# A change to a kernel

A Trainium2 kernel in raw Bass. Each change is traced through the code before it is run; then its result is given, and at the end why.

## The inputs

From the reference program:

~~~python
D_MODEL = 1024
BATCH = 1
SEQ = 1024
DEPTH = 1
GRID_W = 64
CTX_LEN = 256
HEAD_DIM = 64
DIFF_HEADS = 4
DIFF_V_DIM = 2 * HEAD_DIM
GQA_HEADS = 8
GQA_KV_HEADS = 2
MIX_WIDTH = DIFF_HEADS * DIFF_V_DIM + GQA_HEADS * HEAD_DIM
IN_SIZES = (DIFF_HEADS * 2 * HEAD_DIM, DIFF_HEADS * 2 * HEAD_DIM, DIFF_HEADS * DIFF_V_DIM,
            GQA_HEADS * HEAD_DIM, GQA_KV_HEADS * HEAD_DIM, GQA_KV_HEADS * HEAD_DIM)
IN_WIDTH = sum(IN_SIZES)
ROPE_THETA = 10000.0
Q_BLOCK = 128
N_EXPERTS = 64
N_GROUPS = 8
TOPK_GROUPS = 4
TOP_K = 8
EXPERT_DIM = 256
SHARED_DIM = 256
ROUTED_SCALE = 2.5
EXPERT_BLOCK = 256
N_MOD = 6
EPS = 1e-6
kernel_name = "hybrid_diffattn_gqa_moe_dit_block"
_drawn_inputs = setup_inputs
def setup_inputs(seed: int = 0) -> dict:
    key = jax.random.key(seed)
    ks = jax.random.split(key, 32)
    f32 = jnp.float32
    def nrm(k, shape, scale):
        return jax.random.normal(k, shape, f32) * scale
    def gain(k, shape):
        return 1.0 + 0.1 * jax.random.normal(k, shape, f32)
    L, D = DEPTH, D_MODEL
    return {
        "x": nrm(ks[0], (BATCH, SEQ, D), 1.0),
        "c": nrm(ks[1], (BATCH, D), 1.0),
        "ctx": nrm(ks[2], (BATCH, CTX_LEN, D), 1.0),
        "c_ctx": nrm(ks[3], (D,), 1.0),
        "w_mod": nrm(ks[4], (L, D, N_MOD * D), D ** -0.5),
        "b_mod": nrm(ks[5], (L, N_MOD * D), 0.02),
        "g_pre_mix": gain(ks[6], (L, D)),
        "g_post_mix": gain(ks[7], (L, D)),
        "w_in": nrm(ks[8], (L, D, IN_WIDTH), D ** -0.5),
        "q_norm_g": gain(ks[9], (L, HEAD_DIM)),
        "k_norm_g": gain(ks[10], (L, HEAD_DIM)),
        "lambda_q1": nrm(ks[11], (L, HEAD_DIM), 0.1),
        "lambda_k1": nrm(ks[12], (L, HEAD_DIM), 0.1),
        "lambda_q2": nrm(ks[13], (L, HEAD_DIM), 0.1),
        "lambda_k2": nrm(ks[14], (L, HEAD_DIM), 0.1),
        "subln_g": gain(ks[15], (L, DIFF_V_DIM)),
        "w_out": nrm(ks[16], (L, MIX_WIDTH, D), MIX_WIDTH ** -0.5),
        "g_pre_ffn": gain(ks[17], (L, D)),
        "g_post_ffn": gain(ks[18], (L, D)),
        "w_router": nrm(ks[19], (L, D, N_EXPERTS), D ** -0.5),
        "router_bias": nrm(ks[20], (L, N_EXPERTS), 0.01),
        "w_exp_gate": nrm(ks[21], (L, N_EXPERTS, D, EXPERT_DIM), D ** -0.5),
        "w_exp_up": nrm(ks[22], (L, N_EXPERTS, D, EXPERT_DIM), D ** -0.5),
        "w_exp_down": nrm(ks[23], (L, N_EXPERTS, EXPERT_DIM, D), EXPERT_DIM ** -0.5),
        "w_sh_gate": nrm(ks[24], (L, D, SHARED_DIM), D ** -0.5),
        "w_sh_up": nrm(ks[25], (L, D, SHARED_DIM), D ** -0.5),
        "w_sh_down": nrm(ks[26], (L, SHARED_DIM, D), SHARED_DIM ** -0.5),
    }
def setup_inputs(seed=0):
    import zlib
    import numpy as np
    out = dict(_drawn_inputs(seed))
    spreads = {}
    factors = {}
    for name, (base, spread) in spreads.items():
        noise = np.random.default_rng([zlib.crc32(name.encode()), seed]).standard_normal(out[name].shape)
        drawn = base * np.exp(spread * noise) if base else spread * noise
        out[name] = __import__('jax').numpy.asarray(drawn.astype(out[name].dtype))
    for name, factor in factors.items():
        out[name] = (out[name] * factor).astype(out[name].dtype)
    return out
~~~

## The kernel

This version passes the check below. Parts that the changes do not touch are left out, as marked.

~~~python
import math
from contextlib import ExitStack
import numpy as np
import concourse.bass as bass
from concourse import mybir
F32 = mybir.dt.float32
F32R = mybir.dt.float32r
BF16 = mybir.dt.bfloat16
I32 = mybir.dt.int32
U32 = mybir.dt.uint32
ALU = mybir.AluOpType
ACT = mybir.ActivationFunctionType
AX = mybir.AxisListType
P = 128
D = 1024
KD = D // P
SEQ, CTX = 1024, 256
NT, NC = SEQ // P, CTX // P
KT_N = NT + NC
KEYS = SEQ + CTX
HD = 64
DH, GH, GKV = 4, 8, 2
NP = 8
NH = 2 * NP
QKW = 1664
# ... lines 26 to 28 left out
E, FE = 64, 256
NG, TOPG, TOPK = 8, 4, 8
GRID_W = 64
ROUTED_SCALE = 2.5
LAM_INIT = 0.8 - 0.6 * math.exp(-0.3 * 0)
EPS = 1e-6
BIG = 1e30
DIFF_V = 2 * HD
# ... lines 37 to 39 left out
SCALE = HD ** -0.5
class Build:
    def __init__(self, nc):
        self.nc = nc
    def sb(self, st, name, shape, dt=F32):
        return st.enter_context(self.nc.sbuf_tensor(name, shape, dt))
    def pb(self, st, name, shape, dt=F32):
        return st.enter_context(self.nc.psum_tensor(name, shape, dt))
    def sem(self, st, name):
        return st.enter_context(self.nc.semaphore(name))
def chain(eng, s, start=0):
    n = [0]
    def step(ins):
        n[0] += 1
        ins.then_inc(s, 1)
        eng.wait_ge(s, start + n[0])
    step.n = n
    return step
A1, B1, A1C, B1C = range(4)
A2, B2, G1, G2 = range(4)
# ... lines 60 to 66 stand in the diff
    with ExitStack() as ph:
        ring = b.sb(ph, "w_mod_ring", [P, SL, KD, SW])
        cs = b.sb(ph, "c_cols", [P, 2, KD])
        sg = b.sb(ph, "c_sig", [P, 2, KD])
        silu = b.sb(ph, "c_silu", [P, KD, 2])
        mrow = b.sb(ph, "mod_row", [2, 6, D])
        brow = b.sb(ph, "b_mod_row", [2, 6 * D])
        grow = b.sb(ph, "gain_row", [2, 4, D])
        lamv = b.sb(ph, "lambda_vecs", [P, 4, HD])
# ... lines 76 to 78 left out
        s_c = b.sem(ph, "c_loaded")
        s_small = b.sem(ph, "small_loaded")
        s_slab = [b.sem(ph, f"slab_loaded{u}") for u in range(SL)]
        s_exp = b.sem(ph, "m_exp")
# ... lines 83 to 89 left out
        s_dve = b.sem(ph, "m_dve")
# ... lines 91 to 95 left out
        def _(pool):
# ... lines 97 to 99 left out
        def _(sp):
# ... lines 101 to 138 left out
        def _(dve):
# ... lines 140 to 153 left out
            def bias(first, last):
                with dve.Fori(first, last) as i:
                    for u in range(SL):
                        dve.wait_ge(s_prod, i * SL + u + 1)
                        at = i * (SL * SW) + u * SW
# ... lines 159 to 161 left out
            nc.vector.scalar_tensor_tensor(mrow[:, 1], mrow[:, 1], 1.0, grow[:, 0], ALU.add, ALU.mult).then_inc(s_rows, 1)
# ... lines 163 to 165 left out
            nc.vector.tensor_tensor(mrow[:, 5], mrow[:, 5], grow[:, 3], ALU.mult).then_inc(s_rows, 1)
        @block.tensor
        def _(pe):
            pe.wait_ge(s_silu, 1)
            with pe.Fori(0, NS // SL) as i:
                for u in range(SL):
                    pe.wait_ge(s_slab[u], i * 16 + 16)
                    if u == 0:
                        with pe.If(i > 0):
                            pe.wait_ge(s_row, i * SL)
                            pe.nop()
# ... lines 177 to 183 stand in the diff
        kT = b.sb(ph, "kT", [P, 5, KEYS])
        xt = [b.sb(ph, f"x_tile{u}", [P, D]) for u in range(2)]
        hT = [b.sb(ph, f"hT{u}", [P, KD, P]) for u in range(2)]
        qk = b.sb(ph, "qk_rows", [P, QKW])
        t1 = b.sb(ph, "rope_a", [P, QKW])
        t2 = b.sb(ph, "rope_b", [P, QKW])
        rt = [b.sb(ph, f"rope_table{u}", [P, 2, HD]) for u in range(2)]
        junk = b.sb(ph, "square_out", [P, D], BF16)
# ... lines 192 to 196 left out
        psT = b.pb(ph, "ps_transpose", [P, 3, 512])
# ... lines 198 to 214 left out
        s_dve = b.sem(ph, "p_dve")
# ... lines 216 to 229 left out
        def _(sp):
            for u in range(2):
                sp.dma_start(xt[u][:], xa[u * P:(u + 1) * P, :]).then_inc(s_x[u], 16)
# ... lines 233 to 239 stand in the diff
                    sp.dma_start(qT_d[ds(i * 2 + u, 1), :, :, h].rearrange("o p j n -> (o p) j n"),
                                 qTs[h * HD:(h + 1) * HD]).then_inc(s_qd, 16)
            def turn(i, first=False):
                for u in range(2):
                    sp.wait_ge(s_T, i * NGR + (HG[u] + 2))
                    sp.dma_start(xt[u][:], xa[ds(i * (2 * P) + (2 + u) * P, P), :]).then_inc(s_x[u], 16)
                    if not first:
                        store(i - 1, u)
                for u in range(2):
                    sp.wait_ge(s_rope, i * 2 + (u + 1))
                    sp.dma_start(rt[u][:], rope[ds(i * (2 * P) + (2 + u) * P, P)]).then_inc(s_rt[u], 16)
# ... lines 251 to 254 left out
            for t in (TURNS - 2, TURNS - 1):
                for u in range(2):
                    store(t, u)
                cols = slice(0, done) if t == TURNS - 2 else slice(done, KEYS)
# ... lines 259 to 262 left out
        def _(act):
# ... lines 264 to 349 left out
        def _(dve):
            HEAD, STEPS = 3, 2 * (1 + 6 + 1)
# ... lines 352 to 357 left out
            def rotary(step, u, i):
# ... lines 359 to 367 left out
                for at, nh, gain, hs in normed:
                    X = qk[:, at:at + nh * HD].rearrange("p (h d) -> p h d", d=HD)
                    J = t2[:, at:at + nh * HD].rearrange("p (h d) -> p h d", d=HD)
# ... lines 371 to 412 left out
        def _(pe):
# ... lines 414 to 451 left out
            pe.wait_ge(s_win, KD * 16)
            turn(0, True)
            with pe.Fori(1, TURNS) as i:
                turn(i)
            t_qk(TURNS - 1, 0)
            t_qk(TURNS - 1, 1)
# ... lines 458 to 713 stand in the diff
        w_o = b.sb(ph, "w_out_sb", [P, KD, D])
        w_r = b.sb(ph, "w_router_sb", [P, KD, E])
        w_g = b.sb(ph, "w_shared_gu", [P, KD, 2 * FE])
        w_d = b.sb(ph, "w_shared_down", [P, 2, D])
        bias = b.sb(ph, "router_bias_row", [P, E])
        ot = [b.sb(ph, f"o_in{u}", [P, D]) for u in range(2)]
        xr = [b.sb(ph, f"x_in{u}", [P, D]) for u in range(2)]
        oT = [b.sb(ph, f"oT{u}", [P, KD, P]) for u in range(2)]
# ... lines 722 to 730 left out
        ms = b.sb(ph, "mean_squares", [P, 2, 8])
# ... lines 732 to 735 left out
        psT = b.pb(ph, "ps_t", [P, 2, 512])
# ... lines 737 to 739 left out
        S = {n: b.sem(ph, "r_" + n) for n in (
            "weights", "T", "Te", "proj", "sqP", "rs1", "x1", "sqX", "rs2", "h2", "logit", "expR", "gu", "expG",
            "act", "down", "yout", "routed", "h2_stored", "y_stored", "dve", "pool", "hold", "carry", "const")}
        s_o = [b.sem(ph, f"o_loaded{u}") for u in range(2)]
# ... lines 744 to 748 left out
        NW = 5
        @block.sync
        def _(sp):
# ... lines 752 to 757 stand in the diff
            with sp.Fori(0, TURNS - 1) as i:
                for u in range(2):
                    sp.wait_ge(S["T"], i * GR + (GO[u] + 2))
                    sp.dma_start(ot[u][:], o_d[ds(i * (2 * P) + (2 + u) * P, P), :]).then_inc(s_o[u], 16)
                    sp.wait_ge(S["x1"], i * 2 + (u + 1))
                    sp.dma_start(xr[u][:], a["tokens"][ds(i * (2 * P) + (CTX + (2 + u) * P), P), :]).then_inc(s_xr[u], 16)
            sp.wait_ge(S["const"], 48)
        @block.gpsimd
        def _(pool):
            with pool.Fori(0, TURNS) as i:
                for u in range(2):
                    m = ms[:, u]
                    pool.wait_ge(S["sqP"], i * 4 + (2 * u + 2))
                    nc.gpsimd.tensor_tensor(m[:, 2:3], m[:, 0:1], m[:, 1:2], ALU.add).then_inc(S["pool"], 1)
# ... lines 772 to 790 left out
        def _(act):
            for h in range(2):
                cols = slice(h * 512, (h + 1) * 512)
# ... lines 794 to 816 left out
                def exps(u):
                    act.wait_ge(S["logit"], i * 2 + (u + 1))
                    act.activation(sc[:, u], psR[:, 0:E], ACT.Exp, scale=-1.0).then_inc(S["expR"], 1)
                    act.wait_ge(S["gu"], i * 2 + (u + 1))
                    act.activation(ga[u][:], psG[:, 0:FE], ACT.Exp, scale=-1.0).then_inc(S["expG"], 1)
# ... lines 822 to 843 left out
        def _(dve):
# ... lines 845 to 849 left out
            with dve.Fori(0, TURNS) as i:
# ... lines 851 to 857 left out
                    nc.vector.tensor_tensor(X, tmp[:], xr[u][:], ALU.add).then_inc(S["x1"], 1)
# ... lines 859 to 871 left out
                def route(u):
# ... lines 873 to 903 left out
                    EN = entry[:, ds(i * 2 + u, 1)].rearrange("p o e c -> p (o e) c")
# ... lines 905 to 982 left out
        s_dve = b.sem(ph, "t_dve")
# ... lines 984 to 1081 left out
        S = {n: b.sem(ph, "e_" + n) for n in (
            "oh", "pieces", "piecesout", "tok", "xT", "hT", "gu", "exp", "act", "aTp",
            "aH", "aL", "dh", "dl", "dn", "y0", "y1", "target", "scat", "scatok", "landed", "dve", "carry", "zeroed")}
# ... lines 1085 to 1308 left out
def final(b, a, rows, mhalf, x1, y_d, out):
    nc = b.nc
    with ExitStack() as ph:
        yt = b.sb(ph, "y_tiles", [P, NT, D])
        junk = b.sb(ph, "f_square", [P, 2, D], BF16)
        ms = b.sb(ph, "f_mean", [P, 3, NT])
# ... lines 1315 to 1318 left out
        s_o = b.sem(ph, "f_out")
        s_dve = b.sem(ph, "f_dve")
# ... lines 1321 to 1323 left out
        def _(sp):
# ... lines 1325 to 1331 left out
        def _(act):
# ... lines 1333 to 1338 left out
        def _(pool):
# ... lines 1340 to 1345 left out
        def _(dve):
            step = chain(dve, s_dve)
            for t in range(NT):
                dve.wait_ge(s_rs, t + 1)
                step(nc.vector.scalar_tensor_tensor(yt[:, t], yt[:, t], ms[:, 2, t:t + 1], rows[:, G2], ALU.mult, ALU.mult))
                nc.vector.tensor_tensor(yt[:, t], yt[:, t], x1[:, t], ALU.add).then_inc(s_o, 1)
def ds(start, size):
    return bass.ds(start, size)
def program(nc, a, out):
    b = Build(nc)
    qT_d = nc.dram_tensor("qT_scratch", [KT_N, HD, NP, 2, P], F32).ap()
    kT_d = nc.dram_tensor("kT_scratch", [5, P, KEYS], F32).ap()
    mod_d = nc.dram_tensor("mod_scratch", [2, 6, D], F32).ap()
    o_d = nc.dram_tensor("o_scratch", [SEQ, D], F32).ap()
    h2_d = nc.dram_tensor("h2_scratch", [SEQ, D], F32).ap()
# ... lines 1361 to 1367 stand in the diff
        s_rows2 = b.sem(top, "later_rows_loaded")
        with ExitStack() as kv:
# ... lines 1370 to 1386 stand in the diff
        experts(b, a, ident, part, count, entry, rank, tab, h2_d, y_d)
        final(b, a, rows, mhalf, x1, y_d, out)
def rope_table():
    n = HD // 4
    inv = np.float32(10000.0) ** (-np.arange(n, dtype=np.float32) / np.float32(n))
    row = np.repeat(np.arange(SEQ // GRID_W), GRID_W).astype(np.float32)[:, None] * inv
    col = np.tile(np.arange(GRID_W), SEQ // GRID_W).astype(np.float32)[:, None] * inv
    t = np.zeros((KEYS, 2, HD), np.float32)
# ... lines 1395 to 1419 left out
~~~

## The check

Each version is built for the chip and then run in the instruction-level simulator with its race detector on. The run must end, and the outputs must be finite and agree with the reference within bounds. A version can fail by a data race, a semaphore race, a deadlock, NaN or inf, wrong values, a read of memory that it has not written, or a refusal by the build. The simulator fills memory that was never written with NaN and refuses most reads of bytes that still belong to an earlier tile.

## Change 1, to the kernel above

~~~diff
--- before.py
+++ after.py
@@ -60,7 +60,7 @@
 def spread(eng, mod_d, dst, table, s_):
     for r, (who, src) in enumerate(table):
         eng.dma_start(dst[:, r], mod_d[who:who + 1, src, :].broadcast_to([P, D])).then_inc(s_, 16)
-def modulation(b, a, ident, rows1, rows, nlam, mhalf, w_in, s_win, mod_d):
+def modulation(b, a, ident, rows1, nlam, mhalf, w_in, s_win, mod_d):
     nc = b.nc
     SL, SW = 4, 256
     NS = 6 * D // SW
@@ -177,7 +177,7 @@
                     for k in range(KD):
                         last = nc.tensor.matmul(ps[0:2, u, 0:SW], silu[:, k], ring[:, u, k], start=(k == 0), stop=(k == KD - 1))
                     last.then_inc(s_prod, 1)
-def projections(b, a, ident, rows, later_rows, s_rows2, mod_d, mhalf, w_in, s_win, vv, qT_d, kT_d):
+def projections(b, a, ident, rows, mhalf, w_in, s_win, vv, qT_d, kT_d):
     nc = b.nc
     TURNS = KT_N // 2
     with ExitStack() as ph:
@@ -233,7 +233,6 @@
                 sp.dma_start(rt[u][:], rope[u * P:(u + 1) * P]).then_inc(s_rt[u], 16)
             sp.dma_start(gq[:], a["q_norm_g"].broadcast_to([P, HD])).then_inc(s_gain, 16)
             sp.dma_start(gk[:], a["k_norm_g"].broadcast_to([P, HD])).then_inc(s_gain, 16)
-            spread(sp, mod_d, later_rows, [(0, 4), (0, 3), (0, 2), (0, 5)], s_rows2)
             def store(i, u):
                 sp.wait_ge(s_Te, first_qk(i, u) + 4)
                 for h in range(2):
@@ -458,256 +457,425 @@
 def attention(b, a, ident, nlam, mhalf, vv, qT_d, kT_d, o_d):
     nc = b.nc
     NKH = 10
-    KORDER = [8, 9, 0, 1, 2, 3, 4, 5, 6, 7]
-    NAD = 4
-    CW = [(0, 512), (512, 512), (1024, 256)]
-    def pair(k):
-        return (k // 2 + DH) % NP
+    QB = 4
+    KEEP = 4
+    units = []
+    for qb in range(SEQ // (QB * P)):
+        units += [("d", qb, p) for p in range(DH)]
+        units += [("g", qb * QB + t, h) for t in range(QB) for h in range(GKV)]
+    NU = len(units)
+    def n_steps(u):
+        return 4 if units[u][0] == "d" else 2
+    first = [sum(n_steps(v) for v in range(u)) for u in range(NU + 1)]
+    NS = first[NU]
+    n_low = [sum(KT_N for v in range(u) if units[v][0] == "g") for u in range(NU + 1)]
+    n_diff = [sum(1 for v in range(u) if units[v][0] == "d") for u in range(NU + 1)]
+    n_mix = [sum(4 for v in range(u) if units[v][0] == "d") for u in range(NU + 1)]
+    MID = {"d": {1: 1, 3: 2, 6: 3}, "g": {4: 1}}
+    def kv_head(u, row):
+        kind, _, p = units[u]
+        return 2 * p + row if kind == "d" else 2 * DH + p
+    def q_cols(u, i, row):
+        at = row * 512 + i * P if units[u][0] == "d" else (2 * i + row) * P
+        return slice(at, at + P)
+    def q_width(u):
+        return 1024 if units[u][0] == "d" else 512
+    def slots(u, i):
+        return (i, None) if units[u][0] == "d" else (2 * i, 2 * i + 1)
     with ExitStack() as ph:
-        qd = b.sb(ph, "q_twice", [P, 2, NP * P])
-        q2 = b.sb(ph, "q_high_low", [P, 2, NP * P], F32R)
-        ks = b.sb(ph, "k_twice", [P, 3, KEYS])
-        kh = b.sb(ph, "k_high", [P, NKH, KEYS], F32R)
-        kl = b.sb(ph, "k_low", [P, NKH, KEYS], F32R)
-        pr = b.sb(ph, "probs", [P, 2, KEYS])
-        pT = b.sb(ph, "probsT", [P, 2, KT_N, P])
-        mx = b.sb(ph, "chunk_max", [P, 4, 4])
-        nb = b.sb(ph, "neg_max", [P, 4])
-        sm = b.sb(ph, "chunk_sum", [P, 4, 4])
-        rs = b.sb(ph, "row_scale", [P, 8])
-        o1 = b.sb(ph, "o_first", [P, DIFF_V])
-        o2 = b.sb(ph, "o_diff", [P, DIFF_V])
-        oj = b.sb(ph, "o_square", [P, DIFF_V])
-        ob = b.sb(ph, "o_tile", [P, D])
+        qd = b.sb(ph, "q_twice", [P, 1024])
+        qh = b.sb(ph, "q_high", [P, 2, 1024], F32R)
+        ql = b.sb(ph, "q_low", [P, 2, 1024], F32R)
+        ks = b.sb(ph, "k_twice", [P, 2, KEYS])
+        k2 = b.sb(ph, "k_high_low", [P, NKH, KEYS], F32R)
+        vg = b.sb(ph, "v_high_low", [P, KT_N, GKV, 2, HD], F32R)
+        pr = b.sb(ph, "probs", [P, 2, 4, KEYS])
+        pb = b.sb(ph, "probs_second", [P, 2, KEYS])
+        pd = b.sb(ph, "probsT", [P, KEEP, 512])
+        pg = b.sb(ph, "probsT_high_low", [P, KEEP, 2, 512], F32R)
+        oT = b.sb(ph, "oT_head", [P, 512])
+        ow = b.sb(ph, "o_head", [P, 4, P])
+        oq = b.sb(ph, "o_square", [P, 4, P])
+        ob = b.sb(ph, "o_tile", [P, 2, 512])
         sg = b.sb(ph, "sub_gain", [P, DIFF_V])
-        psS = b.pb(ph, "ps_scores", [P, 3, 512])
-        psP = b.pb(ph, "ps_probsT", [P, 3, 512])
-        psO = b.pb(ph, "ps_out", [P, 2, 512])
-        s_q = [b.sem(ph, f"qT_loaded{h}") for h in range(2)]
-        s_qh = [b.sem(ph, f"q_high_ready{h}") for h in range(2)]
-        s_ql = [b.sem(ph, f"q_low_ready{h}") for h in range(2)]
-        s_ka = [b.sem(ph, f"k_loaded{h}") for h in range(NAD)]
-        s_ks = [b.sem(ph, f"k_last_loaded{h}") for h in range(NKH - NAD)]
+        id2 = b.sb(ph, "ident_twice", [P, HD])
+        nm = b.sb(ph, "neg_max", [P, 2, 4])
+        sm = b.sb(ph, "row_sum", [P, 3, 4, 2])
+        cs = b.sb(ph, "second_scale", [P, 2, 2])
+        rs = b.sb(ph, "row_scale", [P, 4])
+        ms = b.sb(ph, "o_mean", [P, 3, 4])
+        psS = b.pb(ph, "ps_scores", [P, 5, 512])
+        psT = b.pb(ph, "ps_probsT", [P, 2, 512])
+        psO = b.pb(ph, "ps_out", [P, 512])
+        s_q = b.sem(ph, "q_loaded")
+        s_qh = b.sem(ph, "q_high_ready")
+        s_ql = b.sem(ph, "q_low_ready")
+        s_k = [b.sem(ph, f"k_loaded{j}") for j in range(2)]
         s_kh = b.sem(ph, "k_high_ready")
         s_kl = b.sem(ph, "k_low_ready")
-        s_kph = b.sem(ph, "k_high_by_pool")
-        s_kpl = b.sem(ph, "k_low_by_pool")
+        s_vh = b.sem(ph, "v_high_ready")
+        s_vl = b.sem(ph, "v_low_ready")
         s_g = b.sem(ph, "sub_gain_loaded")
-        s_qk = b.sem(ph, "scores_chunk")
-        s_nb = b.sem(ph, "neg_max_ready")
-        s_exp = b.sem(ph, "probs_chunk")
-        s_tp = b.sem(ph, "probsT_chunk")
-        s_pta = b.sem(ph, "probsT_by_act")
-        s_ptd = b.sem(ph, "probsT_by_dve")
+        s_id = b.sem(ph, "ident_twice_ready")
+        s_sa = b.sem(ph, "scores_first")
+        s_sb = b.sem(ph, "scores_second")
+        s_ma = b.sem(ph, "max_first")
+        s_m2 = b.sem(ph, "middle_bank_read")
+        s_mb = b.sem(ph, "max_second")
+        s_ea = b.sem(ph, "probs_first")
+        s_eb = b.sem(ph, "probs_second")
+        s_c = b.sem(ph, "second_scale_ready")
+        s_cs = b.sem(ph, "second_scaled")
+        s_mix = b.sem(ph, "probs_mixed")
+        s_tr = b.sem(ph, "probsT_done")
+        s_ev = b.sem(ph, "probsT_out")
+        s_lo = b.sem(ph, "probsT_low_out")
         s_pv = b.sem(ph, "pv_done")
+        s_oT = b.sem(ph, "oT_out")
+        s_ob = b.sem(ph, "o_back")
         s_of = b.sem(ph, "o_bank_read")
         s_ov = b.sem(ph, "o_mean_square")
         s_or = b.sem(ph, "o_rstd")
-        s_ob = b.sem(ph, "o_part")
-        s_od = b.sem(ph, "o_stored")
-        s_obfree = b.sem(ph, "o_tile_free")
-        s_carry = b.sem(ph, "a_carry")
+        s_o = b.sem(ph, "o_ready")
+        s_od = [b.sem(ph, f"o_stored{j}") for j in range(2)]
         s_dve = b.sem(ph, "a_dve")
         block = ph.enter_context(nc.Block())
-        C3 = 3 * NH
-        HALF = NP // 2
-        def k_slot(n):
-            return ks[:, (n - 4) % 3] if n >= 4 else (pr if n < 2 else pT[:].rearrange("p a t n -> p a (t n)"))[:, n % 2]
-        def q_high(act, t, h):
-            act.wait_ge(s_q[h], t * 32 + 32)
-            act.activation(q2[:, h], qd[:, h], ACT.Copy).then_inc(s_qh[h], 1)
-        def q_low(dve, t, h):
-            dve.wait_ge(s_qh[h], t + 1)
-            nc.vector.tensor_tensor(q2[HD:P, h], qd[HD:P, h], q2[HD:P, h].bitcast(F32), ALU.subtract).then_inc(s_ql[h], 1)
+        S = psS[:].rearrange("p b n -> p (b n)")
         @block.sync
         def _(sp):
-            sp.dma_start(sg[:], a["subln_g"].broadcast_to([P, DIFF_V])).then_inc(s_g, 16)
-            def load_q(tile, h):
+            def load_k(hd):
+                if hd >= 2:
+                    sp.wait_ge(s_kl, hd - 1)
                 for r in range(2):
-                    sp.dma_start(qd[r * HD:(r + 1) * HD, h].rearrange("p (j a n) -> p j a n", j=HALF, a=2),
-                                 qT_d[ds(tile, 1), :, (1 - h) * HALF:(2 - h) * HALF].rearrange("o p j a n -> (o p) j a n")).then_inc(s_q[h], 16)
-            def load_k(n):
-                p, h = divmod(KORDER[n], 2)
+                    sp.dma_start(ks[r * HD:(r + 1) * HD, hd % 2],
+                                 kT_d[hd // 2, (hd % 2) * HD:(hd % 2 + 1) * HD, :]).then_inc(s_k[hd % 2], 16)
+            def load_q(u):
+                kind, t, p = units[u]
+                if u >= 1:
+                    sp.wait_ge(s_ql, u)
                 for r in range(2):
                     rr = slice(r * HD, (r + 1) * HD)
-                    s_ = s_ka[n] if n < NAD else s_ks[n - NAD]
-                    sp.dma_start(k_slot(n)[rr], kT_d[p, h * HD:(h + 1) * HD, :]).then_inc(s_, 16)
+                    if kind == "d":
+                        for c in range(2):
+                            sp.dma_start(qd[rr, c * 512:(c + 1) * 512].rearrange("p (t n) -> p t n", n=P),
+                                         qT_d[NC + t * QB:NC + (t + 1) * QB, :, p, c].rearrange("t p n -> p t n")).then_inc(s_q, 16)
+                    else:
+                        sp.dma_start(qd[rr, 0:512].rearrange("p (j n) -> p j n", n=P),
+                                     qT_d[NC + t, :, DH:NP, p]).then_inc(s_q, 16)
+            def store(u):
+                kind, t, p = units[u]
+                sp.wait_ge(s_o, u + 1)
+                if kind == "d":
+                    sp.dma_start(o_d[t * QB * P:(t + 1) * QB * P, p * DIFF_V:(p + 1) * DIFF_V].rearrange("(t p) n -> p t n", p=P),
+                                 ob[:, u % 2].rearrange("p (t n) -> p t n", n=P)).then_inc(s_od[u % 2], 16)
+                else:
+                    sp.dma_start(o_d[t * P:(t + 1) * P, 512 + p * 256:512 + (p + 1) * 256], ob[:, u % 2, 0:256]).then_inc(s_od[u % 2], 16)
+            sp.dma_start(sg[:], a["subln_g"].broadcast_to([P, DIFF_V])).then_inc(s_g, 16)
             load_k(0)
-            load_q(NC, 0)
-            for n in range(1, NAD + 3):
-                load_k(n)
-            load_q(NC, 1)
-            for n in range(NAD + 3, NKH):
-                sp.wait_ge(s_kpl, n - NAD - 2)
-                load_k(n)
-            with sp.Fori(0, NT - 1) as i:
-                for h in range(2):
-                    sp.wait_ge(s_ql[h], i + 1)
-                    sp.sem_inc(s_carry, 1)
-                    load_q(i + (NC + 1), h)
-            sp.wait_ge(s_ql[0], NT)
-            load_q(NC, 0)
+            load_q(0)
+            load_k(1)
+            load_q(1)
+            for hd in range(2, NKH):
+                load_k(hd)
+            for u in range(NU):
+                if u + 2 < NU:
+                    load_q(u + 2)
+                if u >= 1:
+                    store(u - 1)
+            store(NU - 1)
+            sp.wait_ge(s_od[0], ((NU + 1) // 2) * 16)
+            sp.wait_ge(s_od[1], (NU // 2) * 16)
+        n_qdma = [sum(4 if units[v][0] == "d" else 2 for v in range(u)) for u in range(NU + 1)]
+        def rstd(pool, u):
+            pool.wait_ge(s_ov, n_diff[u] + 1)
+            nc.gpsimd.tensor_tensor(ms[:, 2], ms[:, 1], mhalf[:, 0:4], ALU.pow).then_inc(s_or, 1)
         @block.gpsimd
         def _(pool):
-            pool.sem_inc(s_obfree, 1)
-            for n in range(NAD, NKH):
-                hd = KORDER[n]
-                pool.wait_ge(s_ks[n - NAD], 32)
-                nc.gpsimd.tensor_copy(kh[:, hd], k_slot(n)).then_inc(s_kph, 1)
-                pool.wait_ge(s_kph, n - NAD + 1)
-                nc.gpsimd.tensor_tensor(kl[:, hd], k_slot(n), kh[:, hd].bitcast(F32), ALU.subtract).then_inc(s_kpl, 1)
-            with pool.Fori(0, NT) as i:
-                for p in range(DH):
-                    pool.wait_ge(s_ov, i * DH + (p + 1))
-                    nc.gpsimd.tensor_tensor(rs[:, 5:6], rs[:, 3:4], mhalf[:, 0:1], ALU.pow).then_inc(s_or, 1)
-                pool.wait_ge(s_ob, i * DH + DH)
-                pool.wait_ge(s_of, i * NH + (NH + 2))
-                pool.sem_inc(s_carry, 1)
-                pool.dma_start(o_d[ds(i * P, P), :], ob[:]).then_inc(s_od, 16)
-                pool.wait_ge(s_od, i * 16 + 16)
-                pool.sem_inc(s_obfree, 1)
+            for u in range(NU):
+                if units[u][0] != "d":
+                    continue
+                for i in range(4):
+                    s, n = first[u] + i, n_mix[u] + i
+                    B = pb[:, s % 2]
+                    A = pr[:, u % 2, i]
+                    pool.wait_ge(s_c, n + 1)
+                    nc.gpsimd.tensor_scalar(B, B, cs[:, n % 2, 1:2], None, ALU.mult).then_inc(s_cs, 1)
+                    pool.wait_ge(s_cs, n + 1)
+                    nc.gpsimd.tensor_tensor(A, A, B, ALU.add).then_inc(s_mix, 1)
+                    if i == 1 and u > 0 and units[u - 1][0] == "d":
+                        rstd(pool, u - 1)
+                nxt = u + 1
+                if nxt >= NU or units[nxt][0] != "d":
+                    rstd(pool, u)
         @block.scalar
         def _(act):
-            act.sem_inc(s_exp, 3)
-            for n in range(NAD):
-                act.wait_ge(s_ka[n], 32)
-                act.activation(kh[:, KORDER[n]], k_slot(n), ACT.Copy).then_inc(s_kh, 1)
-                if n == 0:
-                    q_high(act, 0, 0)
-            def exps(i, k):
-                act.wait_ge(s_nb, i * NH + (k + 1))
-                for j, (o, w) in enumerate(CW):
-                    act.activation(pr[:, k % 2, o:o + w], psS[:, j, 0:w], ACT.Exp, bias=nb[:, k % 4:k % 4 + 1],
-                                   scale=SCALE, accum_out=sm[:, k % 4, j:j + 1]).then_inc(s_exp, 1)
-            exps(0, 0)
-            with act.Fori(0, NT) as i:
-                for k in range(NH):
-                    for j in (0, 2):
-                        o, w = CW[j]
-                        act.wait_ge(s_tp, i * C3 + (3 * k + j + 1))
-                        act.activation(pT[:, k % 2, o // P:(o + w) // P], psP[:, j, 0:w].rearrange("p (t n) -> p t n", n=P),
-                                       ACT.Copy).then_inc(s_pta, 1)
-                    exps(i, k + 1)
-                    if k == 2:
-                        q_high(act, i, 1)
-                    if k == 10:
-                        act.wait_ge(s_qk, i * C3 + C3 // 2)
-                        q_high(act, i + 1, 0)
+            def k_high(hd):
+                act.wait_ge(s_k[hd % 2], (hd // 2 + 1) * 32)
+                act.activation(k2[:, hd], ks[:, hd % 2], ACT.Copy).then_inc(s_kh, 1)
+            def q_high(u):
+                act.wait_ge(s_q, n_qdma[u + 1] * 16)
+                if u >= 2:
+                    act.wait_ge(s_sb, first[u - 1])
+                w = q_width(u)
+                act.activation(qh[:, u % 2, 0:w], qd[:, 0:w], ACT.Copy, scale=SCALE).then_inc(s_qh, 1)
+            def exp_a(u, i):
+                s, (x, _) = first[u] + i, slots(u, i)
+                act.wait_ge(s_ma, s + 1)
+                act.wait_ge(s_m2, s + 1)
+                if u >= 2:
+                    act.wait_ge(s_tr, (u - 1) * KT_N)
+                act.activation(pr[:, u % 2, x], S[:, 0:KEYS], ACT.Exp, bias=nm[:, s % 2, 0:1],
+                               accum_out=sm[:, u % 3, x, 0:1]).then_inc(s_ea, 1)
+            def exp_b(u, i):
+                s, (x, y) = first[u] + i, slots(u, i)
+                act.wait_ge(s_mb, s + 1)
+                if y is None:
+                    if n_mix[u] + i >= 2:
+                        act.wait_ge(s_mix, n_mix[u] + i - 1)
+                    dst, acc = pb[:, s % 2], sm[:, u % 3, x, 1:2]
+                else:
+                    dst, acc = pr[:, u % 2, y], sm[:, u % 3, y, 0:1]
+                act.activation(dst, S[:, KEYS:2 * KEYS], ACT.Exp, bias=nm[:, s % 2, 1:2], accum_out=acc).then_inc(s_eb, 1)
+            def out_p(u, kt):
+                g = u * KT_N + kt
+                act.wait_ge(s_tr, g + 1)
+                if g >= KEEP:
+                    act.wait_ge(s_pv, g - KEEP + 1)
+                dst = pd[:, g % KEEP] if units[u][0] == "d" else pg[:, g % KEEP, 0]
+                act.activation(dst, psT[:, g % 2], ACT.Copy).then_inc(s_ev, 1)
+            def out_o(u):
+                act.wait_ge(s_pv, (u + 1) * KT_N)
+                if u >= 1:
+                    act.wait_ge(s_ob, u)
+                act.activation(oT[:], psO[:], ACT.Copy).then_inc(s_oT, 1)
+            for hd in range(2):
+                k_high(hd)
+                if hd == 0:
+                    q_high(0)
+            late = list(range(2, NKH))
+            for i in range(n_steps(0)):
+                exp_a(0, i)
+                k_high(late.pop(0))
+                exp_b(0, i)
+                if i == 0:
+                    q_high(1)
+            act.activation(vg[:, :, :, 0], vv[:, :, 512:640].rearrange("p t (h d) -> p t h d", d=HD), ACT.Copy).then_inc(s_vh, 1)
+            for u in range(NU):
+                nxt = n_steps(u + 1) if u + 1 < NU else 0
+                mid = MID[units[u + 1][0]] if u + 1 < NU else {}
+                pend = []
+                if u + 1 < NU:
+                    pend = [(u + 1, 0)]
+                for kt in range(KT_N):
+                    out_p(u, kt)
+                    if kt == 0 and pend:
+                        exp_a(*pend[0])
+                    if kt == 1 and pend:
+                        exp_b(*pend[0])
+                        pend = []
+                    if kt == 4 and u + 2 < NU:
+                        q_high(u + 2)
+                    if kt >= 1 and kt - 1 in mid:
+                        exp_a(u + 1, mid[kt - 1])
+                    if kt >= 2 and kt - 2 in mid:
+                        exp_b(u + 1, mid[kt - 2])
+                    if late and kt in (2, 5):
+                        k_high(late.pop(0))
+                out_o(u)
         @block.vector
         def _(dve):
-            dve.sem_inc(s_of, 2)
+            step = chain(dve, s_dve)
             dve.wait_ge(s_g, 16)
-            first = chain(dve, s_dve)
-            first(nc.vector.tensor_scalar_mul(sg[:], sg[:], 1.0 - LAM_INIT))
-            for n in range(NAD):
-                hd = KORDER[n]
-                dve.wait_ge(s_kh, n + 1)
-                nc.vector.tensor_tensor(kl[:, hd], k_slot(n), kh[:, hd].bitcast(F32), ALU.subtract).then_inc(s_kl, 1)
-                if n == 0:
-                    q_low(dve, 0, 0)
-            STEPS = NH * 3 + DH * (2 + 3) + GH * 2
-            def maxes(step, i, k):
-                for j, (o, w) in enumerate(CW):
-                    dve.wait_ge(s_qk, i * C3 + (3 * k + j + 1))
-                    ins = nc.vector.reduce_max(mx[:, k % 4, j:j + 1], psS[:, j, 0:w], AX.X)
-                    if j == 1:
-                        step(ins)
-                step(ins)
-                step(nc.vector.reduce_max(mx[:, k % 4, 3:4], mx[:, k % 4, 0:3], AX.X))
-                nc.vector.tensor_scalar_mul(nb[:, k % 4:k % 4 + 1], mx[:, k % 4, 3:4], -SCALE).then_inc(s_nb, 1)
-            maxes(first, 0, 0)
-            with dve.Fori(0, NT) as i:
-                step = chain(dve, s_dve, i * STEPS + 4)
-                def finish(k):
-                    p, h = pair(k), k % 2
-                    dve.wait_ge(s_pv, i * NH + (k + 1))
-                    r = rs[:, 0:1]
-                    step(nc.vector.reduce_sum(r, sm[:, k % 4, 0:3], AX.X))
-                    step(nc.vector.reciprocal(rs[:, 1:2], r))
-                    r = rs[:, 1:2]
-                    if p < DH and h == 0:
-                        nc.vector.tensor_scalar_mul(o1[:], psO[:, k % 2, 0:DIFF_V], r).then_inc(s_of, 1)
-                    elif p < DH:
-                        step(nc.vector.tensor_tensor(rs[:, 2:3], r, nlam[:], ALU.mult))
-                        dve.wait_ge(s_of, i * NH + (k + 2))
-                        nc.vector.scalar_tensor_tensor(o2[:], psO[:, k % 2, 0:DIFF_V], rs[:, 2:3], o1[:], ALU.mult, ALU.add).then_inc(s_of, 1)
-                        dve.wait_ge(s_of, i * NH + (k + 3))
-                        nc.vector.tensor_tensor_reduce(out=oj[:], in0=o2[:], in1=o2[:], scale=1.0 / DIFF_V, scalar=EPS,
-                                                       op0=ALU.mult, op1=ALU.add, accum_out=rs[:, 3:4]).then_inc(s_ov, 1)
-                        dve.wait_ge(s_or, i * DH + (p + 1))
-                        nc.vector.scalar_tensor_tensor(ob[:, p * DIFF_V:(p + 1) * DIFF_V], o2[:], rs[:, 5:6], sg[:],
-                                                       ALU.mult, ALU.mult).then_inc(s_ob, 1)
-                    else:
-                        j = p - DH
-                        at = 512 + (j + 4 * h) * HD
-                        nc.vector.tensor_scalar_mul(ob[:, at:at + HD], psO[:, k % 2, 0:HD], r).then_inc(s_of, 1)
-                for k in range(NH):
-                    maxes(step, i, k + 1)
-                    o, w = CW[1]
-                    dve.wait_ge(s_tp, i * C3 + (3 * k + 2))
-                    nc.vector.tensor_copy(pT[:, k % 2, o // P:(o + w) // P], psP[:, 1, 0:w].rearrange("p (t n) -> p t n", n=P)).then_inc(s_ptd, 1)
-                    if k == 2:
-                        dve.wait_ge(s_obfree, i + 1)
-                    if k >= 2:
-                        finish(k - 2)
-                    if k == 3:
-                        q_low(dve, i, 1)
-                    if k == 11:
-                        q_low(dve, i + 1, 0)
-                finish(NH - 2)
-                finish(NH - 1)
-                assert step.n[0] == STEPS, step.n[0]
+            step(nc.vector.tensor_scalar_mul(sg[:], sg[:], 1.0 - LAM_INIT))
+            nc.vector.tensor_tensor(id2[:], ident[:, 0:HD], ident[:, HD:P], ALU.add).then_inc(s_id, 1)
+            def k_low(hd):
+                dve.wait_ge(s_kh, hd + 1)
+                nc.vector.tensor_tensor(k2[HD:P, hd], ks[HD:P, hd % 2], k2[HD:P, hd].bitcast(F32), ALU.subtract).then_inc(s_kl, 1)
+            def q_low(u):
+                dve.wait_ge(s_qh, u + 1)
+                w = q_width(u)
+                nc.vector.scalar_tensor_tensor(ql[:, u % 2, 0:w], qd[:, 0:w], SCALE, qh[:, u % 2, 0:w].bitcast(F32),
+                                               ALU.mult, ALU.subtract).then_inc(s_ql, 1)
+            def max_a(s):
+                dve.wait_ge(s_sa, s + 1)
+                if s >= 2:
+                    dve.wait_ge(s_ea, s - 1)
+                nc.vector.tensor_reduce(nm[:, s % 2, 0:1], S[:, 0:KEYS], AX.X, ALU.max, negate=True).then_inc(s_ma, 1)
+                nc.vector.tensor_reduce(nm[:, s % 2, 2:3], S[:, KEYS:1536], AX.X, ALU.max, negate=True).then_inc(s_m2, 1)
+            def max_b(s):
+                dve.wait_ge(s_sb, s + 1)
+                if s >= 2:
+                    dve.wait_ge(s_eb, s - 1)
+                step(nc.vector.tensor_reduce(nm[:, s % 2, 3:4], S[:, 1536:2 * KEYS], AX.X, ALU.max, negate=True))
+                dve.wait_ge(s_m2, s + 1)
+                nc.vector.tensor_tensor(nm[:, s % 2, 1:2], nm[:, s % 2, 2:3], nm[:, s % 2, 3:4], ALU.min).then_inc(s_mb, 1)
+            def second_scale(u, i):
+                if units[u][0] != "d":
+                    return
+                s, n = first[u] + i, n_mix[u] + i
+                dve.wait_ge(s_ea, s + 1)
+                dve.wait_ge(s_eb, s + 1)
+                step(nc.vector.reciprocal(cs[:, n % 2, 0:1], sm[:, u % 3, i, 1:2]))
+                if n >= 2:
+                    dve.wait_ge(s_cs, n - 1)
+                nc.vector.scalar_tensor_tensor(cs[:, n % 2, 1:2], sm[:, u % 3, i, 0:1], nlam[:, 0:1], cs[:, n % 2, 0:1],
+                                               ALU.mult, ALU.mult).then_inc(s_c, 1)
+            def low_p(u, kt):
+                if units[u][0] != "g":
+                    return
+                g = u * KT_N + kt
+                dve.wait_ge(s_ev, g + 1)
+                nc.vector.tensor_tensor(pg[:, g % KEEP, 1], psT[:, g % 2], pg[:, g % KEEP, 0].bitcast(F32), ALU.subtract).then_inc(s_lo, 1)
+            def finish(u):
+                dve.wait_ge(s_ob, u + 1)
+                if u >= 2:
+                    dve.wait_ge(s_od[u % 2], (u // 2) * 16)
+                step(nc.vector.reciprocal(rs[:], sm[:, u % 3, :, 0]))
+                if units[u][0] == "d":
+                    nc.vector.tensor_tensor(ow[:], psO[:].rearrange("p (t n) -> p t n", n=P),
+                                            rs[:].unsqueeze(2).broadcast_to([P, 4, P]), ALU.mult).then_inc(s_of, 1)
+                    dve.wait_ge(s_of, u + 1)
+                    step(nc.vector.tensor_tensor(oq[:], ow[:], ow[:], ALU.mult))
+                    step(nc.vector.tensor_reduce(ms[:, 0], oq[:], AX.X, ALU.add))
+                    nc.vector.tensor_scalar(ms[:, 1], ms[:, 0], 1.0 / DIFF_V, EPS, ALU.mult, ALU.add).then_inc(s_ov, 1)
+                else:
+                    nc.vector.tensor_tensor(ob[:, u % 2, 0:256].rearrange("p (j d) -> p j d", d=HD),
+                                            psO[:, 0:256].rearrange("p (j d) -> p j d", d=HD),
+                                            rs[:].unsqueeze(2).broadcast_to([P, 4, HD]), ALU.mult).then_inc(s_of, 1)
+                    dve.wait_ge(s_of, u + 1)
+                    dve.sem_inc(s_o, 1)
+            def finish_norm(u):
+                if units[u][0] != "d":
+                    return
+                dve.wait_ge(s_or, n_diff[u] + 1)
+                step(nc.vector.tensor_tensor(ow[:], ow[:], ms[:, 2].unsqueeze(2).broadcast_to([P, 4, P]), ALU.mult))
+                nc.vector.tensor_tensor(ob[:, u % 2].rearrange("p (t n) -> p t n", n=P), ow[:],
+                                        sg[:].unsqueeze(1).broadcast_to([P, 4, P]), ALU.mult).then_inc(s_o, 1)
+            late = list(range(2, NKH))
+            k_low(0)
+            q_low(0)
+            k_low(1)
+            for i in range(n_steps(0)):
+                max_a(i)
+                max_b(i)
+                k_low(late.pop(0))
+                second_scale(0, i)
+                if i == 0:
+                    q_low(1)
+            dve.wait_ge(s_vh, 1)
+            nc.vector.tensor_tensor(vg[:, :, :, 1], vv[:, :, 512:640].rearrange("p t (h d) -> p t h d", d=HD),
+                                    vg[:, :, :, 0].bitcast(F32), ALU.subtract).then_inc(s_vl, 1)
+            for u in range(NU):
+                mid = MID[units[u + 1][0]] if u + 1 < NU else {}
+                if u + 1 < NU:
+                    max_a(first[u + 1])
+                for kt in range(KT_N):
+                    if kt == 0 and u + 1 < NU:
+                        max_b(first[u + 1])
+                    low_p(u, kt)
+                    if kt == 1 and u >= 1:
+                        finish(u - 1)
+                    if kt == 2:
+                        if u + 1 < NU:
+                            second_scale(u + 1, 0)
+                        if late:
+                            k_low(late.pop(0))
+                    if kt == 5 and late:
+                        k_low(late.pop(0))
+                    if kt == 4 and u >= 1:
+                        finish_norm(u - 1)
+                    if kt == 5 and u + 2 < NU:
+                        q_low(u + 2)
+                    if kt in mid:
+                        max_a(first[u + 1] + mid[kt])
+                    if kt >= 1 and kt - 1 in mid:
+                        max_b(first[u + 1] + mid[kt - 1])
+                    if kt >= 3 and kt - 3 in mid:
+                        second_scale(u + 1, mid[kt - 3])
+            finish(NU - 1)
+            finish_norm(NU - 1)
         @block.tensor
         def _(pe):
-            def qk_(i, k):
-                p, h = pair(k), k % 2
-                hd = min(p, 4) * 2 + h
-                if k % 8 == 0:
-                    pe.wait_ge(s_ql[(k // 8) % 2], i + (k // NH + 1))
-                n = KORDER.index(hd)
-                if n < NAD:
-                    pe.wait_ge(s_kl, n + 1)
+            def qk(u, i):
+                s = first[u] + i
+                if i == 0:
+                    pe.wait_ge(s_ql, u + 1)
+                pe.wait_ge(s_kl, kv_head(u, 1) + 1)
+                if s >= 1:
+                    pe.wait_ge(s_ea, s)
+                for row, at, key, w in ((0, 0, 0, 512), (0, 512, 512, 512), (0, 1024, 1024, 256), (1, 1280, 0, 256),
+                                        (1, 1536, 256, 512), (1, 2048, 768, 512)):
+                    if at == 1024 and s >= 1:
+                        pe.wait_ge(s_eb, s)
+                    cols = q_cols(u, i, row)
+                    for part in (qh, ql):
+                        last = nc.tensor.matmul(S[:, at:at + w], part[:, u % 2, cols], k2[:, kv_head(u, row), key:key + w],
+                                                start=(part is qh), stop=(part is ql))
+                    if at == 1280:
+                        last.then_inc(s_sa, 1)
+                last.then_inc(s_sb, 1)
+            def tr(u, kt):
+                g = u * KT_N + kt
+                if g >= 2:
+                    v = (g - 2) // KT_N
+                    if units[v][0] == "g":
+                        pe.wait_ge(s_lo, n_low[v] + (g - 2) % KT_N + 1)
+                    else:
+                        pe.wait_ge(s_ev, g - 1)
+                for j in range(4):
+                    if kt == 0:
+                        if units[u][0] == "d":
+                            pe.wait_ge(s_mix, n_mix[u] + j + 1)
+                        else:
+                            pe.wait_ge(s_ea, first[u] + j // 2 + 1)
+                            pe.wait_ge(s_eb, first[u] + j // 2 + 1)
+                    last = nc.tensor.transpose(psT[:, g % 2, j * P:(j + 1) * P], pr[:, u % 2, j, kt * P:(kt + 1) * P], ident[:])
+                last.then_inc(s_tr, 1)
+            def pv(u, kt):
+                g = u * KT_N + kt
+                pe.wait_ge(s_ev, g + 1)
+                if kt == 0 and u >= 1:
+                    pe.wait_ge(s_of, u)
+                if units[u][0] == "d":
+                    p = units[u][2]
+                    last = nc.tensor.matmul(psO[:], vv[:, kt, p * DIFF_V:(p + 1) * DIFF_V], pd[:, g % KEEP],
+                                            start=(kt == 0), stop=(kt == KT_N - 1))
                 else:
-                    pe.wait_ge(s_kpl, n - NAD + 1)
-                at = (k % 8) * P
-                for j, (o, w) in enumerate(CW):
-                    pe.wait_ge(s_exp, i * C3 + (3 * k + j + 1))
-                    for part in (kh, kl):
-                        last = nc.tensor.matmul(psS[:, j, 0:w], q2[:, (k // 8) % 2, at:at + P], part[:, hd, o:o + w],
-                                                start=(part is kh), stop=(part is kl))
-                    last.then_inc(s_qk, 1)
-            def pv(i, k):
-                p, h = pair(k), k % 2
-                c, w = (p * DIFF_V, DIFF_V) if p < DH else (512 + h * HD, HD)
-                for t in range(KT_N):
-                    if t == 0:
-                        pe.wait_ge(s_of, i * NH + (k + 1))
-                        pe.wait_ge(s_pta, i * (2 * NH) + (2 * k + 1))
-                    if t == 4:
-                        pe.wait_ge(s_ptd, i * NH + (k + 1))
-                    if t == 8:
-                        pe.wait_ge(s_pta, i * (2 * NH) + (2 * k + 2))
-                    last = nc.tensor.matmul(psO[:, k % 2, 0:w], pT[:, k % 2, t], vv[:, t, c:c + w],
-                                            start=(t == 0), stop=(t == KT_N - 1))
+                    pe.wait_ge(s_vl, 1)
+                    pe.wait_ge(s_lo, n_low[u] + kt + 1)
+                    for part in range(2):
+                        last = nc.tensor.matmul(psO[:], vg[:, kt, units[u][2]].rearrange("p a d -> p (a d)"), pg[:, g % KEEP, part],
+                                                start=(kt + part == 0), stop=(kt == KT_N - 1 and part == 1))
                 last.then_inc(s_pv, 1)
-            qk_(0, 0)
-            with pe.Fori(0, NT) as i:
-                for k in range(NH):
-                    qk_(i, k + 1)
-                    for j, (o, w) in enumerate(CW):
-                        pe.wait_ge(s_exp, i * C3 + (3 * k + j + 4))
-                        if k >= 1:
-                            if j == 1:
-                                pe.wait_ge(s_ptd, i * NH + k)
-                            else:
-                                pe.wait_ge(s_pta, i * (2 * NH) + (2 * k - 1 + j // 2))
-                        for t in range(w // P):
-                            last = nc.tensor.transpose(psP[:, j, t * P:(t + 1) * P], pr[:, k % 2, o + t * P:o + (t + 1) * P], ident[:])
-                        last.then_inc(s_tp, 1)
-                    if k >= 1:
-                        pv(i, k - 1)
-                pv(i, NH - 1)
-def output_and_router(b, a, ident, rows, s_rows2, mhalf, x1, entry, mask, before, part, count, o_d, h2_d, y_d):
+            def back(u):
+                pe.wait_ge(s_oT, u + 1)
+                for j in range(4):
+                    if units[u][0] == "d":
+                        last = nc.tensor.transpose(psO[:, j * P:(j + 1) * P], oT[:, j * P:(j + 1) * P], ident[:])
+                    else:
+                        pe.wait_ge(s_id, 1)
+                        last = nc.tensor.matmul(psO[:, j * HD:(j + 1) * HD], oT[:, j * P:(j + 1) * P], id2[:], start=True, stop=True)
+                last.then_inc(s_ob, 1)
+            for i in range(n_steps(0)):
+                qk(0, i)
+            qk(1, 0)
+            LAG = 3
+            for u in range(NU):
+                mid = MID[units[u + 1][0]] if u + 1 < NU else {}
+                for kt in range(KT_N):
+                    tr(u, kt)
+                    if kt == 1 and u >= 1:
+                        back(u - 1)
+                    if kt >= LAG:
+                        pv(u, kt - LAG)
+                    if kt in mid:
+                        qk(u + 1, mid[kt])
+                if u + 2 < NU:
+                    qk(u + 2, 0)
+                for kt in range(KT_N - LAG, KT_N):
+                    pv(u, kt)
+            back(NU - 1)
+def output_and_router(b, a, ident, rows, s_rows2, mod_d, mhalf, x1, entry, mask, before, part, count, o_d, h2_d, y_d):
     nc = b.nc
     TURNS = NT // 2
     with ExitStack() as ph:
@@ -752,6 +920,7 @@
             for u in range(2):
                 sp.dma_start(ot[u][:], o_d[u * P:(u + 1) * P, :]).then_inc(s_o[u], 16)
                 sp.dma_start(xr[u][:], a["tokens"][CTX + u * P:CTX + (u + 1) * P, :]).then_inc(s_xr[u], 16)
+            spread(sp, mod_d, rows, [(0, 4), (0, 3), (0, 2), (0, 5)], s_rows2)
             sp.dma_start(before[:], a["k_before"]).then_inc(S["const"], 16)
             sp.dma_start(part[:, 0:1], a["k_part"]).then_inc(S["const"], 16)
             sp.dma_start(count[:], a["k_count"]).then_inc(S["const"], 16)
@@ -1361,7 +1530,6 @@
     y_d = nc.dram_tensor("y_scratch", [SEQ + P, D], F32).ap()
     with ExitStack() as top:
         ident = b.sb(top, "ident", [P, P])
-        rows = b.sb(top, "mod_rows", [P, 4, D])
         nlam = b.sb(top, "neg_lambda", [P, 1])
         mhalf = b.sb(top, "minus_half_eps", [P, 32])
         s_win = b.sem(top, "w_in_loaded")
@@ -1370,17 +1538,18 @@
             with ExitStack() as ph:
                 w_in = ph.enter_context(nc.sbuf_tensor("w_in_sb", [P, KD, INW], F32, side="right"))
                 rows1 = ph.enter_context(nc.sbuf_tensor("first_norm_rows", [P, 4, D], F32, side="right"))
-                modulation(b, a, ident, rows1, rows, nlam, mhalf, w_in, s_win, mod_d)
+                modulation(b, a, ident, rows1, nlam, mhalf, w_in, s_win, mod_d)
                 vv = b.sb(kv, "values", [P, KT_N, VW])
-                projections(b, a, ident, rows1, rows, s_rows2, mod_d, mhalf, w_in, s_win, vv, qT_d, kT_d)
+                projections(b, a, ident, rows1, mhalf, w_in, s_win, vv, qT_d, kT_d)
             attention(b, a, ident, nlam, mhalf, vv, qT_d, kT_d, o_d)
+        rows = b.sb(top, "mod_rows", [P, 4, D])
         x1 = b.sb(top, "x1", [P, NT, D])
         entry = b.sb(top, "entries", [P, NT, E, NPC], BF16)
         mask = b.sb(top, "chosen", [P, NT, E], BF16)
         before = b.sb(top, "before", [P, P])
         part = b.sb(top, "partition", [P, 2])
         count = b.sb(top, "count_row", [P, 9 * P])
-        output_and_router(b, a, ident, rows, s_rows2, mhalf, x1, entry, mask, before, part, count, o_d, h2_d, y_d)
+        output_and_router(b, a, ident, rows, s_rows2, mod_d, mhalf, x1, entry, mask, before, part, count, o_d, h2_d, y_d)
         rank = b.sb(top, "rank", [P, NT, E])
         tab = b.sb(top, "block_table", [1, 6, P + 8], I32)
         routing_tables(b, ident, before, part, entry, mask, rank, tab)
~~~

### Trace

1. The diff in its own order.
   - `modulation` loses the parameter `rows`. `projections` loses `later_rows`, `s_rows2`, `mod_d` and its `spread` call.
   - `attention` is rewritten. SBUF gets `qd`, `qh`, `ql`, `ks`, `k2`, `vg`, `pr`, `pb`, `pd`, `pg`, `oT` and small tiles. PSUM gets `psS` (5 banks), `psT` (2) and `psO` (1). All semaphores and all five engine programs are new.
   - `output_and_router` gains `mod_d` and issues the `spread` of four rows on `s_rows2`.
   - `program` allocates `rows` after the `kv` scope.

2. Space in attention, in bytes per partition.
   - `qd` 4096, `qh` 8192, `ql` 8192, `ks` 10240, `k2` 51200, `vg` 10240, `pr` 40960, `pb` 10240, `pd` 8192, `pg` 16384. These come to 167936.
   - `oT`, `ow`, `oq` add 6144, `ob` 4096, `sg` 512, `id2` 256, and the small ones 208, giving 179152.
   - `vv` reaches at least column 640, so it takes 25600 if `VW` is 640 (its line is left out). `ident`, `nlam` and `mhalf` add 644. The total is 205396.
   - The Trainium skill's SBUF page gives about 208 KiB usable, 212992 bytes. The old 16384 bytes of `rows` would not have fitted, which explains the move. PSUM is exactly 8 banks.

3. Who writes `rows` before its first read? `spread(sp, mod_d, rows, [(0, 4), (0, 3), (0, 2), (0, 5)], s_rows2)` keeps the same table, the same four increments of 16 and the same semaphore. `rows` exists before `output_and_router` is called, and `final` reads the same tensor. The waits on `s_rows2` are in lines left out, but their total of 64 is unchanged.

4. Layout of the operands.
   - Old code used `pair(k)` and `h`, with `hd = min(p, 4) * 2 + h`. New `kv_head` gives `2 * p + row` for "d" and `8 + p` for "g", which agree.
   - For "g", `qT_d[NC + t, :, DH:NP, p]` puts query j of KV head p at columns `j*128`. The output goes to `512 + p*256 + j*64`, the old `(j + 4 * h) * HD`.
   - `qh` and `ql` each hold q twice, and `k2` stacks high over low, so the two matmuls sum all four products. `SCALE` is 0.125 and is applied to both.
   - For "d", A + (nlam·sumA/sumB)·B divided by sumA is the old difference.

5. Bank 2 of `psS` is shared by both rows: columns 1024:1280 and 1280:1536. Can two engines meet there?
   - PE writes at 1024 only after `pe.wait_ge(s_eb, s)`. `max_a` waits for `s_sa`, which comes after both halves. `exp_a` waits for `s_ma` and `s_m2`, so DVE has left bank 2.
   - `max_b` reads banks 3 and 4 meanwhile, and `exp_b` waits for `s_mb`.
   - The second `start` clears bits but not data, as the PSUM page states, and the first group is already closed by then. No conflict.

6. Early ring reuse.
   - `nm[:, s % 2, 2:3]` is rewritten by `max_a(s)` after `s_sa >= s+1`. That needs `s_eb >= s`, hence `s_mb` of step s-1, so the read in `max_b(s-2)` has finished.
   - `pb` slot s%2 is guarded by `act.wait_ge(s_mix, n_mix[u] + i - 1)`. `psT` slot g%2 is guarded by `pe.wait_ge(s_ev, g - 1)` where step g - 2 belongs to a "d" unit, and by the wait on `s_lo` where it belongs to a "g" unit.
   - `qd` has one buffer. `load_q(u)` waits `s_ql >= u`, so only one unit's DMAs are in flight on `s_q`.

7. SP's order by hand. It issues `load_k(0)`, `load_q(0)`, `load_k(1)`, then `load_q(1)` after `s_ql >= 1`. Then comes `for hd in range(2, NKH): load_k(hd)`, each with `sp.wait_ge(s_kl, hd - 1)`: hd 2 waits for 1, hd 5 for 4, hd 8 for 7, hd 9 for 8. Only afterwards does `for u in range(NU)` begin, whose first action is `load_q(2)`.

8. ACT's order by hand.
   - `k_high(0)`, `q_high(0)` and `k_high(1)` come first. `n_steps(0)` is 4, so the loop with `late.pop(0)` does heads 2, 3, 4, 5, and `q_high(1)` follows i = 0. `q_high(1)` needs `s_q >= 8*16 = 128`, which loads 0 and 1 supply.
   - In unit 0, kt = 2 performs `k_high(6)`. kt = 4 performs `q_high(2)` through `if kt == 4 and u + 2 < NU`. kt = 5 would perform `k_high(7)`.

9. DVE mirrors this. `k_low(2..5)` run in the prologue, `k_low(6)` at u = 0, kt = 2, and `k_low(7)` at u = 0, kt = 5. Each waits `dve.wait_ge(s_kh, hd + 1)`, so `k_low(7)` needs `s_kh = 8`, which is `k_high(7)`.

10. Can `q_high(2)` at kt = 4 be satisfied?
   - Units 0, 1 and 2 are all "d", so `n_qdma[3]` is 12 and the wait is `act.wait_ge(s_q, 192)`. Loads 0 and 1 give 128. The other 64 come from `load_q(2)` alone.
   - SP reaches `load_q(2)` only past `load_k(9)`, which waits `s_kl >= 8`.
   - The eighth increment of `s_kl` is `k_low(7)`, which needs `k_high(7)`. ACT issues that at kt = 5, behind `q_high(2)`. `s_kl` has no other increment, nor has `s_kh`.
   - The cycle is ACT `q_high(2)` → SP `load_q(2)` → SP `load_k(9)` → DVE `k_low(7)` → ACT `k_high(7)` → ACT `q_high(2)`. Each engine waits in its own program order, so no timing avoids it.

11. Is ACT certain to get to kt = 4 without another failure?
   - `tr(0, 0)` needs `s_mix` 1 to 4. Pool supplies them from `s_c`, which DVE sends in the prologue after `s_ea` and `s_eb`.
   - `out_p(0, kt)` needs `s_tr`. At kt = 4, g = 4 also needs `s_pv >= 1`, and PE issues `pv(0, 0)` at kt = 3. Its `s_ev >= 1` is already met.
   - `exp_a(1, 0)` and `exp_b(1, 0)` use `qk(1, 0)`, which needs `s_kl >= 4`. Mid step 1 is served on PE after `tr(0, 1)` and on ACT at kt = 2 and 3.
   - `vg` is written from `vv` and followed by `s_vh`, then `s_vl`. Nothing before the stop is unordered.

12. Remaining places, briefly. The `sm` ring of three is protected because `finish(u-1)` precedes the `max_a` that releases `exp_a(u+2, 0)`. `psO` is handed over by `s_oT`, `s_ob` and `s_of` in turn. Neither adds a fault, and unit 1 is never completed anyway.

13. Weighing. Space, banks, layout and the moved rows close. The cycle in step 10 follows from exact counts (192 against 128, and 8 against 7) and holds on every schedule. It is met in unit 0 of attention, before any output is written. The forecast is a deadlock, with ACT at `q_high(2)`, SP at `load_k(9)` and DVE soon stopped behind them.

Verdict before the run: it deadlocks (chance of passing: 3 in 100).

### Result

The version deadlocked.

~~~text
DeadlockException: Deadlock detected!
simulate(): machine quiescent with 54 timeline(s) still parked — deadlock:
  core 0 I-1522: parked on SemWait { wait: SyncWait { sync_type: semaphore, id: 142, ant_name: Some("k_low_ready"), wait_mode: sem_ge_imm, wait_value: Some(8), wait_reg: None }, receive_overhead_ns: 0 }
  core 0 I-1679: parked on SemWait { wait: SyncWait { sync_type: semaphore, id: 164, ant_name: Some("o_mean_square"), wait_mode: sem_ge_imm, wait_value: Some(1), wait_reg: None }, receive_overhead_ns: 35 }
  core 0 I-1865: parked on SemWait { wait: SyncWait { sync_type: semaphore, id: 136, ant_name: Some("q_loaded"), wait_mode: sem_ge_imm, wait_value: Some(192), wait_reg: None }, receive_overhead_ns: 4 }
[cut]
~~~

## Why change 1 failed

Another version passed the same check. Against the failing version:

~~~diff
--- before.py
+++ after.py
@@ -577,8 +577,10 @@
             load_q(1)
             for hd in range(2, NKH):
                 load_k(hd)
+                if hd == 7:
+                    load_q(2)
             for u in range(NU):
-                if u + 2 < NU:
+                if 0 < u < NU - 2:
                     load_q(u + 2)
                 if u >= 1:
                     store(u - 1)
@@ -591,22 +593,27 @@
             nc.gpsimd.tensor_tensor(ms[:, 2], ms[:, 1], mhalf[:, 0:4], ALU.pow).then_inc(s_or, 1)
         @block.gpsimd
         def _(pool):
-            for u in range(NU):
-                if units[u][0] != "d":
-                    continue
-                for i in range(4):
-                    s, n = first[u] + i, n_mix[u] + i
-                    B = pb[:, s % 2]
-                    A = pr[:, u % 2, i]
-                    pool.wait_ge(s_c, n + 1)
-                    nc.gpsimd.tensor_scalar(B, B, cs[:, n % 2, 1:2], None, ALU.mult).then_inc(s_cs, 1)
-                    pool.wait_ge(s_cs, n + 1)
-                    nc.gpsimd.tensor_tensor(A, A, B, ALU.add).then_inc(s_mix, 1)
-                    if i == 1 and u > 0 and units[u - 1][0] == "d":
-                        rstd(pool, u - 1)
-                nxt = u + 1
-                if nxt >= NU or units[nxt][0] != "d":
-                    rstd(pool, u)
+            def mix(u, i):
+                s, n = first[u] + i, n_mix[u] + i
+                B = pb[:, s % 2]
+                A = pr[:, u % 2, i]
+                pool.wait_ge(s_c, n + 1)
+                nc.gpsimd.tensor_scalar(B, B, cs[:, n % 2, 1:2], None, ALU.mult).then_inc(s_cs, 1)
+                pool.wait_ge(s_cs, n + 1)
+                nc.gpsimd.tensor_tensor(A, A, B, ALU.add).then_inc(s_mix, 1)
+            def rstd(u):
+                pool.wait_ge(s_ov, n_diff[u] + 1)
+                nc.gpsimd.tensor_tensor(ms[:, 2], ms[:, 1], mhalf[:, 0:4], ALU.pow).then_inc(s_or, 1)
+            for i in range(4):
+                mix(0, i)
+            for u in range(1, NU + 1):
+                if u >= 2 and units[u - 2][0] == "d":
+                    rstd(u - 2)
+                if u < NU and units[u][0] == "d":
+                    for i in range(4):
+                        mix(u, i)
+            if units[NU - 1][0] == "d":
+                rstd(NU - 1)
         @block.scalar
         def _(act):
             def k_high(hd):
~~~

Two cycles exist. SP runs `for hd in range(2, NKH): load_k(hd)` to the end before `load_q(2)`. `load_k(9)` waits `s_kl` >= 8, whose eighth increment is `k_low(7)`. That needs `k_high(7)`, which ACT issues at unit 0, kt 5, behind `q_high(2)` at kt 4. `q_high(2)` waits `s_q` >= 12*16 = 192, and loads 0 and 1 give 128. The first and third printed waits are this cycle.

The second printed wait is `rstd(pool, u - 1)` at u = 1, i == 1, with `s_ov` >= 1. `finish(0)` supplies that after `back(0)`, which PE issues behind `tr(1, 0)`. There j = 2 waits `s_mix` >= 4+2+1 = 7, while Pool has given 6 and adds more only after `rstd`. This cycle alone would park Pool here; with Pool's order as it is, ACT held at `q_high(2)` would park it here too. In this run PE does not reach `tr(1, 0)`: by the code it stops in unit 0, kt 6, at `qk(1, 3)`, which waits `s_ea` >= 7 with 6 given, because ACT is held at `q_high(2)`. No PE wait is in the printed part.

The repair cures both. `if hd == 7: load_q(2)` waits only for `q_low(1)`, and `0 < u` drops the duplicate. The new Pool loop does all four `mix(1, i)` before `rstd(0)`. Either half alone would still deadlock (not run).

The rule comes from the code: each engine meets its waits in program order, and these counts can never be reached. A chip would hang too, as the debugging page says of unsatisfiable semaphore waits.

The trace in hindsight. Step 10 decided it. Its counts, 192 against 128 and `s_kl` 8 against 7, recount correctly and match two printed waits.

Step 12 is false: "Neither adds a fault", said of the `sm` ring and the `psO` handover through `s_oT`, `s_ob` and `s_of`. `back(0)` can never be issued, because `tr(1, 0)` needs `s_mix` 7 with 6 given, and Pool waits for `s_ov` 1. The trace never followed `rstd` inside unit 1, so it leaves the `o_mean_square` wait unexplained; the passing version does not have this cycle. Step 1 also overstates in saying that all semaphores are new: `s_kh`, `s_kl`, `s_g`, `s_pv`, `s_of` and some others stand in both versions.

The space sum, 205396 bytes, recounts, but its `vv` term rested on the left-out `VW`. The waits on `s_rows2` in step 3 are also left out. The pass of the repaired version supports both.

To carry over. When a change interleaves loads or per-unit work on in-order engines, follow every wait at each queue position to its producer's position, on every engine including Pool. After finding one cycle, still trace the next unit for another.
